# A change to a kernel

A Trainium2 kernel in Tile. Each change is traced through the code before it is run; then its result is given, and at the end why.

## The inputs

From the reference program:

~~~python
D_MODEL = 1024
BATCH = 1
SEQ = 1024
DEPTH = 2
N_MIXERS = 2
Q_BLOCK = 128
EPS = 1e-6
POS_OFFSET_MAX = 4096
MLA_HEADS = 16
MLA_NOPE = 64
MLA_ROPE = 32
MLA_V = 64
MLA_Q_RANK = 384
MLA_KV_RANK = 256
ROPE_BASE = 10000.0
MLA_GATE = MLA_HEADS * MLA_V
MLA_IN = MLA_Q_RANK + MLA_KV_RANK + MLA_ROPE + MLA_GATE
DIFF_HD = 64
DIFF_HEADS = D_MODEL // (2 * DIFF_HD)
DIFF_W = DIFF_HEADS * 2 * DIFF_HD
DIFF_IN = 4 * DIFF_W
N_MLA = (DEPTH + 1) // 2
N_DIFF = DEPTH // 2
kernel_name = "hybrid_mla_diffattn_adaln_encoder"
_drawn_inputs = setup_inputs
def setup_inputs(seed: int = 0) -> dict:
    key = jax.random.key(seed)
    ks = jax.random.split(key, 24)
    f32 = jnp.float32
    D = D_MODEL
    def nrm(k, shape, fan_in):
        return jax.random.normal(k, shape, f32) * (fan_in ** -0.5)
    def gain(k, shape):
        return 1.0 + 0.02 * jax.random.normal(k, shape, f32)
    x = jax.random.normal(ks[0], (BATCH, SEQ, D), f32)
    c = jax.random.normal(ks[1], (BATCH, D), f32)
    offs = jax.random.randint(ks[2], (BATCH, 1), 0, POS_OFFSET_MAX, dtype=jnp.int32)
    positions = (offs + jnp.arange(SEQ, dtype=jnp.int32)[None, :]).astype(jnp.int32)
    return {
        "x": x,
        "c": c,
        "positions": positions,
        "ada_w": nrm(ks[3], (DEPTH, D, 3 * D), D),
        "ada_b": 0.02 * jax.random.normal(ks[4], (DEPTH, 3 * D), f32),
        "norm_g": gain(ks[5], (DEPTH, D)),
        "mla_w_in": nrm(ks[6], (N_MLA, D, MLA_IN), D),
        "mla_q_norm_g": gain(ks[7], (N_MLA, MLA_Q_RANK)),
        "mla_w_q_up": nrm(ks[8], (N_MLA, MLA_Q_RANK, MLA_HEADS * (MLA_NOPE + MLA_ROPE)), MLA_Q_RANK),
        "mla_kv_norm_g": gain(ks[9], (N_MLA, MLA_KV_RANK)),
        "mla_w_kv_up": nrm(ks[10], (N_MLA, MLA_KV_RANK, MLA_HEADS * (MLA_NOPE + MLA_V)), MLA_KV_RANK),
        "mla_w_o": nrm(ks[11], (N_MLA, MLA_GATE, D), MLA_GATE),
        "diff_w_in": nrm(ks[12], (N_DIFF, D, DIFF_IN), D),
        "diff_lq1": 0.1 * jax.random.normal(ks[13], (N_DIFF, DIFF_HD), f32),
        "diff_lk1": 0.1 * jax.random.normal(ks[14], (N_DIFF, DIFF_HD), f32),
        "diff_lq2": 0.1 * jax.random.normal(ks[15], (N_DIFF, DIFF_HD), f32),
        "diff_lk2": 0.1 * jax.random.normal(ks[16], (N_DIFF, DIFF_HD), f32),
        "diff_head_g": gain(ks[17], (N_DIFF, 2 * DIFF_HD)),
        "diff_w_o": nrm(ks[18], (N_DIFF, DIFF_W, D), DIFF_W),
        "final_g": gain(ks[19], (D,)),
    }
def setup_inputs(seed=0):
    import zlib
    import numpy as np
    out = dict(_drawn_inputs(seed))
    spreads = {}
    factors = {'ada_b': 2.768,
     'norm_g': 5.533,
     'mla_q_norm_g': 8.0,
     'mla_kv_norm_g': 8.0,
     'diff_lq1': 3.784,
     'diff_lk1': 5.814,
     'diff_lq2': 3.726,
     'diff_lk2': 5.218,
     'diff_head_g': 8.0,
     'final_g': 2.822}
    for name, (base, spread) in spreads.items():
        noise = np.random.default_rng([zlib.crc32(name.encode()), seed]).standard_normal(out[name].shape)
        drawn = base * np.exp(spread * noise) if base else spread * noise
        out[name] = __import__('jax').numpy.asarray(drawn.astype(out[name].dtype))
    for name, factor in factors.items():
        out[name] = (out[name] * factor).astype(out[name].dtype)
    return out
~~~

## The kernel

This version passes the check below. Parts that the changes do not touch are left out, as marked.

~~~python
import math
from contextlib import ExitStack
import concourse.bass as bass
import concourse.tile as tile
from concourse import mybir
from concourse.masks import make_identity
F32 = mybir.dt.float32
F32R = mybir.dt.float32r
I32 = mybir.dt.int32
AF = mybir.ActivationFunctionType
ALU = mybir.AluOpType
AX = mybir.AxisListType
PSUM = bass.MemoryType.PSUM
DRAM = bass.MemoryType.DRAM
P = 128
D = 1024
# ... lines 17 to 19 left out
QR, KVR, ROPE = 384, 256, 32
LAT = QR + KVR + ROPE
H0, NOPE, HV = 16, 64, 64
QK0 = NOPE + ROPE
# ... lines 24 to 38 left out
    for _ in range(7):
# ... lines 40 to 45 left out
def body(tc, x, c, positions, ada_w, ada_b, norm_g, mla_w_in, mla_q_norm_g, mla_w_q_up,
         mla_kv_norm_g, mla_w_kv_up, mla_w_o, diff_w_in, diff_lq1, diff_lk1, diff_lq2,
         diff_lk2, diff_head_g, diff_w_o, final_g, out, dbg=None):
    nc = tc.nc
    ctx = ExitStack()
    with ctx:
# ... lines 52 to 54 left out
        psp = ctx.enter_context(tc.tile_pool(name="ps", bufs=2, space=PSUM))
# ... lines 56 to 61 left out
        def page(shape=(P, D), dt=F32, name="pg"):
            return pgp.tile(list(shape), dt, tag="pg", name=nm(name))
        def S_():
            return psp.tile([P, 2, 512], F32, tag="S", name=nm("S"))
# ... lines 66 to 68 left out
            return psp.tile([P, 512], F32, tag="A", name=nm("A"))
        def cl(n, tag, bufs=2, dt=F32):
            return col.tile([P, n], dt, tag=tag, bufs=bufs, name=nm(tag))
        def cst(shape, name, dt=F32):
            return const.tile(list(shape), dt, name=name)
        V, A, G, T = nc.vector, nc.scalar, nc.gpsimd, nc.tensor
# ... lines 75 to 82 left out
        def lo(eng, o, i, h):
            (V if eng == "V" else G).tensor_tensor(o, i, f(h), op=ALU.subtract)
        def rsqrt_steps(v, y, t):
# ... lines 86 to 89 left out
            for _ in range(3):
# ... lines 91 to 94 left out
                V.scalar_tensor_tensor(y, t, 1.5, y, op0=ALU.add, op1=ALU.mult)
                yield 1
        def rsqrt(v, n):
            y, t = cl(n, f"rsy{n}"), cl(n, f"rst{n}")
            for _ in rsqrt_steps(v, y, t):
# ... lines 100 to 107 left out
        class Rows:
            def __init__(self, name):
                self.name = name
                self.t = {}
            def alloc(self, hf, js=range(4)):
                for j in js:
                    for z in range(2):
                        self.t[z, hf, j] = page((P, 2, 512), F32R, self.name)
            def half(self, z, k, hf):
                return self.t[z, hf, k // 2][:, k % 2, :]
            def tile(self, z, k, st):
                return self.half(z, k, st // 4)[:, (st % 4) * P:(st % 4 + 1) * P]
# ... lines 120 to 125 stand in the diff
        pi = page((P, 3, P), I32, "scratch")
        prow, pint = pi[0:8, 0], pi[0:8, 1:3]
        cT, colsT, posT = cst([P, 8], "cT"), cst([P, 72], "colsT"), cst([P, 24], "posT")
        gq, gkv = colsT[:, 64:67], colsT[:, 67:69]
# ... lines 130 to 139 left out
        def small_columns():
            A.activation(ce, crow, AF.Tanh, scale=0.5)
            V.tensor_scalar(ce, ce, 0.5, 0.5, op0=ALU.mult, op1=ALU.add)
            V.tensor_tensor(ce, ce, crow, op=ALU.mult)
            tp = T_()
            T.transpose(tp[:, 0:8], ce, ident[0:8, 0:8])
            V.tensor_copy(cT, tp[:, 0:8])
            tp = T_()
            T.transpose(tp[:, 0:69], rows[0:69, :], ident[0:69, 0:69])
            V.tensor_copy(colsT[:, 0:69], tp[:, 0:69])
            V.tensor_scalar(pint[:, 0, :], prow, 16, None, op0=ALU.arith_shift_right)
            V.tensor_scalar(pint[:, 1, :], prow, 65535, None, op0=ALU.bitwise_and)
            V.tensor_copy(pfl[:, 0, :], prow)
            V.tensor_copy(pfl[:, 1:3, :], pint)
            tp = T_()
            for j in range(3):
                T.transpose(tp[:, j * 8:j * 8 + 8], pfl[:, j, :], ident[0:8, 0:8])
            V.tensor_copy(posT, tp[:, 0:24])
# ... lines 158 to 164 stand in the diff
                (V if e == "V" else G).tensor_scalar(src[j], src[j], r[:, j:j + 1], 1.0, op0=ALU.mult, op1=ALU.mult)
        def transpose4(xn, kt):
            tp = T_()
            for j in range(4):
# ... lines 169 to 182 stand in the diff
                tp = T_()
                for i in range(4):
                    T.transpose(tp[:, i * P:(i + 1) * P], acc[:, (4 * j + i) * P:(4 * j + i + 1) * P], ident)
                V.tensor_reduce(red[:, part, 4 * j:4 * j + 4], tp.rearrange("p (a b) -> p a b", b=P),
                                axis=AX.X, op=ALU.add)
        def ada_cols(layer, res):
            red = cst([P, 2, 8], f"ada{layer}")
            for part in range(2):
                for acc in ada_acc(layer, part):
                    yield
                ada_red(acc, red, part)
            b, a = red[:, 0, :], red[:, 1, :]
            V.tensor_tensor(red.rearrange("p a b -> p (a b)"), red.rearrange("p a b -> p (a b)"), ab[layer], op=ALU.add)
            V.scalar_tensor_tensor(a, a, 1.0, ng[layer], op0=ALU.add, op1=ALU.mult)
            res += [a, b]
            yield
        def ada_gate(layer, res):
            for acc in ada_acc(layer, 2):
                yield
            g = page(name="gate")
            nc.sync.dma_start(g[0:1, :], ada_b[layer:layer + 1, 2 * D:3 * D])
            V.tensor_tensor(acc[0:1, :], acc[0:1, :], g[0:1, :], op=ALU.add)
            for j in range(2):
                tp = A_()
                T.matmul(tp, ones, acc[:, j * 512:(j + 1) * 512], start=True, stop=True)
# ... lines 208 to 220 stand in the diff
            return (lambda k, s: tiles[k // kn][0][:, k % kn, s]), (lambda k, s: tiles[k // kn][1][:, k % kn, s])
        def silu_of(ps, o, n):
            e = page(name="sig")[:, 0:n]
# ... lines 224 to 232 stand in the diff
            return h_, l_
        def o_split(oT, og, hf, k):
            src = og[k][:, hf * 512:(hf + 1) * 512]
            hi("A", oT.half(0, k, hf), src)
            lo("V", oT.half(1, k, hf), src, oT.half(0, k, hf))
        def out_mm(ps, st, oT, wo, ks):
            for n in range(2):
                cn = slice(n * 512, (n + 1) * 512)
                for k in ks:
                    T.matmul(ps[:, n], oT.tile(0, k, st), wo[k][0][:, cn], start=k == 0, stop=False)
                    T.matmul(ps[:, n], oT.tile(0, k, st), wo[k][1][:, cn], start=False, stop=False)
                    T.matmul(ps[:, n], oT.tile(1, k, st), wo[k][0][:, cn], start=False, stop=k == 7)
        def project_out(st, oT, wo, gate, res, o, ps=None):
            if ps is None:
                ps = S_()
                out_mm(ps, st, oT, wo, range(8))
            V.tensor_tensor(o, ps.rearrange("p a b -> p (a b)"), gate, op=ALU.mult)
            G.tensor_tensor(o, o, res, op=ALU.add)
        def pump(g, n=1):
            for _ in range(n):
                if next(g, 0) == 0:
                    return
        NL = LAT // 2
        xt = []
        for st in range(8):
            t = page(name="x")
            nc.sync.dma_start(t, x[0, st * P:(st + 1) * P, :])
# ... lines 260 to 273 stand in the diff
            u = (k * 2 + n) * 2 + z
            if u // 3 == len(wlp):
                wlp.append(page((P, 3, NL), F32R, "wlp"))
            return wlp[u // 3][:, u % 3, :]
        ab0 = cst([P, 2, 8], "ab0")
        hT = Rows("hT")
        acc3 = [S_(), S_(), (A_(), A_())]
        half = lambda ps, n: (ps[n][:, 0:NL] if isinstance(ps, tuple) else ps[:, n, 0:NL])
        def lat_mm(ps, st, ks):
            for n in range(2):
                for k in ks:
                    o = half(ps, n)
# ... lines 286 to 311 stand in the diff
            tp = T_()
            for i in range(4):
                T.transpose(tp[:, i * P:(i + 1) * P], acc[:, i // 2, (i % 2) * P:(i % 2 + 1) * P], ident)
            cs = slice(2 * c, 2 * c + 2)
            V.tensor_reduce(ab0[:, :, cs], tp.rearrange("p (q a b) -> p q a b", q=2, b=P), axis=AX.X, op=ALU.add)
            V.tensor_tensor(ab0[:, :, cs], ab0[:, :, cs], ab[0].rearrange("p (a b) -> p a b", b=8)[:, :, cs], op=ALU.add)
            V.scalar_tensor_tensor(ab0[:, 1, cs], ab0[:, 1, cs], 1.0, ng[0][:, cs], op0=ALU.add, op1=ALU.mult)
            for hf in range(2):
                hT.alloc(hf, (c,))
                for kt in (2 * c, 2 * c + 1):
                    sl = slice(hf * 512, (hf + 1) * 512)
# ... lines 323 to 335 stand in the diff
        ang, inv = tr[:, 0], tr[:, 4, 0]
        for i, v in enumerate(INV_FREQ):
            G.memset(inv[:, i:i + 1], v)
        V.tensor_tensor(ang, posT[:, 0:8].unsqueeze(2).to_broadcast([P, 8, 16]),
                        inv.unsqueeze(1).to_broadcast([P, 8, 16]), op=ALU.mult)
        trig = []
        for i, off in enumerate((0.25, 0.0)):
            kk, r = tr[:, 3], tr[:, 1 + i]
            V.tensor_scalar(kk, ang, 0.5 / math.pi, off, op0=ALU.mult, op1=ALU.add)
            V.tensor_scalar(kk, kk, ROUND, None, op0=ALU.add)
            V.tensor_scalar(kk, kk, ROUND, None, op0=ALU.subtract)
            src = ang
            for p in two_pi_parts():
                V.scalar_tensor_tensor(r, kk, -p, src, op0=ALU.mult, op1=ALU.add)
                src = r
            if off:
                V.tensor_scalar(r, r, 0.5 * math.pi, None, op0=ALU.add)
            V.tensor_scalar(r, r, 3.1415925, -3.1415925, op0=ALU.min, op1=ALU.max)
# ... lines 354 to 363 stand in the diff
                ps = acc3[st]
            else:
                ps = S_()
                lat_mm(ps, st, range(8))
            t = page((P, LAT), name="lat")
            if isinstance(ps, tuple):
                for n in range(2):
# ... lines 371 to 380 stand in the diff
            G.tensor_tensor(tmp[:, 0:16], x1, cc, op=ALU.mult)
            G.tensor_tensor(tmp[:, 16:32], x2, sn, op=ALU.mult)
            G.tensor_tensor(tmp[:, 32:48], x1, sn, op=ALU.mult)
            G.tensor_tensor(tmp[:, 48:64], x2, cc, op=ALU.mult)
            G.tensor_tensor(krs[:, j, 0:16], tmp[:, 0:16], tmp[:, 16:32], op=ALU.subtract)
            G.tensor_tensor(krs[:, j, 16:32], tmp[:, 32:48], tmp[:, 48:64], op=ALU.add)
        def lat_norm(hf):
            lat, sq, sk, krs = lats[hf]
            ms = cl(8, "msl")
            V.tensor_scalar(ms[:, 0:4], sq, 1.0 / QR, EPS, op0=ALU.mult, op1=ALU.add)
            V.tensor_scalar(ms[:, 4:8], sk, 1.0 / KVR, EPS, op0=ALU.mult, op1=ALU.add)
            r = rsqrt(ms, 8)
            for j in range(4):
                G.tensor_scalar(lat[j][:, 0:QR], lat[j][:, 0:QR], r[:, j:j + 1], 1.0, op0=ALU.mult, op1=ALU.mult)
                G.tensor_scalar(lat[j][:, QR:QR + KVR], lat[j][:, QR:QR + KVR], r[:, 4 + j:5 + j], 1.0, op0=ALU.mult, op1=ALU.mult)
# ... lines 396 to 407 stand in the diff
        def gate_tile(w):
            wh, wlo = w
            o = page(name="og")
            al = slice(0, P)
            ps = S_()
            for hf in range(2):
                mm3(ps[:, hf], range(8), lambda k: wh(k, al), lambda k: wlo(k, al),
                    lambda k: hT.half(0, k, hf), lambda k: hT.half(1, k, hf))
            silu_of(ps.rearrange("p a b -> p (a b)"), o, D)
            og.append(o)
        def trig_T():
            res = []
            for src in (cosA, sinA):
                dst, rep = page(name="trigT"), page((P, 8, 8, 16), name="rep")
                for st in range(8):
                    V.tensor_scalar(rep[:, st], src[:, st].unsqueeze(1).to_broadcast([P, 8, 16]), SC0, None, op0=ALU.mult)
                for hf in range(2):
# ... lines 425 to 427 left out
                    A.activation(dst[:, hf * 512:(hf + 1) * 512], tp, AF.Copy)
                res.append(dst)
            return res
        RD = drp.tile([2, H0, ROPE, D], F32R, name="RD")
        def rope_weights(g):
            rwh, rwl = page((P, 3, 2, 8, 16), F32R, "rwh"), page((P, 3, 2, 8, 16), F32R, "rwl")
            for pr in range(4):
                h0 = g * 8 + 2 * pr
                raw = page((P, 3, 2, QK0), name="qraw")
                nc.sync.dma_start(raw.rearrange("p a b c -> p a (b c)"),
                                  mla_w_q_up[0, :, h0 * QK0:(h0 + 2) * QK0].rearrange("(j p) n -> p j n", p=P))
                for X in range(2):
                    s_ = raw[:, :, :, NOPE + X * 16:NOPE + X * 16 + 16]
                    d_ = slice(2 * pr, 2 * pr + 2)
                    hi("P", rwh[:, :, X, d_, :], s_)
                    lo("P", rwl[:, :, X, d_, :], s_, rwh[:, :, X, d_, :])
            w_ = lambda t, k, X: t[:, k, X].rearrange("p a b -> p (a b)")
            return (lambda k, X: w_(rwh, k, X)), (lambda k, X: w_(rwl, k, X))
        def rope_half(g, w, hf):
            sl = slice(hf * 512, (hf + 1) * 512)
            px = []
            for X in range(2):
                ps = A_()
                mm3(ps, range(3), lambda k: w[0](k, X), lambda k: w[1](k, X),
                    lambda k: latH[k][:, sl], lambda k: latL[k][:, sl])
                px.append(ps)
            m, m2 = page((P, 2, 512), name="rm"), page((P, 2, 512), name="rm")
            rh, rl = page((P, 2, 512), F32R, "rh"), page((P, 2, 512), F32R, "rl")
            V.tensor_tensor(m[:, 0], px[0], cosT[:, sl], op=ALU.mult)
            V.tensor_tensor(m[:, 1], px[0], sinT[:, sl], op=ALU.mult)
            V.tensor_tensor(m2[:, 0], px[1], sinT[:, sl], op=ALU.mult)
            V.tensor_tensor(m2[:, 1], px[1], cosT[:, sl], op=ALU.mult)
            G.tensor_tensor(m[:, 0], m[:, 0], m2[:, 0], op=ALU.subtract)
            G.tensor_tensor(m[:, 1], m[:, 1], m2[:, 1], op=ALU.add)
            hi("A", rh, m)
            lo("P", rl, m, rh)
# ... lines 464 to 488 stand in the diff
            elif m in (1, 4):
                rw = rope_weights(m // 4)
            elif m in (2, 3, 5, 6):
                g, hf = divmod(m - 2 - (m > 4), 2)
                rope_half(g, rw, hf)
            if m == 4:
                pump(ada, 99)
# ... lines 496 to 511 stand in the diff
                for i in range(4):
                    Vt[4 * qd + i] = page((P, 8, P), F32R, "V2")
            ps = A_()
            for j in range(2):
                st = 2 * s2 + j
                sl = slice(st * P, (st + 1) * P)
                mm3(ps[:, j * 256:(j + 1) * 256], range(2), lambda k: latH[3 + k][:, sl],
                    lambda k: latL[3 + k][:, sl], lambda k: w[:, 0, k], lambda k: w[:, 1, k])
            pv = ps.rearrange("p (a b c) -> p a b c", a=2, b=4)
            for i in range(4):
                t = Vt[4 * qd + i]
                h_, l_ = t[:, 2 * s2:2 * s2 + 2, 0:64], t[:, 2 * s2:2 * s2 + 2, 64:128]
# ... lines 524 to 530 stand in the diff
                              mla_w_q_up[0, :, h0 * QK0:(h0 + 2) * QK0].rearrange("(j p) n -> p j n", p=P))
# ... lines 532 to 541 stand in the diff
        def q_half(pr, qw, hf):
            ps = A_()
            mm3(ps, range(3), lambda k: qw(0, k), lambda k: qw(1, k),
                lambda k: latH[k][:, hf * 512:(hf + 1) * 512], lambda k: latL[k][:, hf * 512:(hf + 1) * 512])
            for i in range(2):
                h = 2 * pr + i
                q = Qt[h, hf] = page((QK0, 2, 512), F32R, "Q")
                for z in range(2):
                    nc.sync.dma_start(f(q[NOPE:QK0, z]), f(RD[z, h, :, hf * 512:(hf + 1) * 512]))
                src = ps[i * 64:(i + 1) * 64, :]
                A.activation(q[0:64, 0], src, AF.Copy, scale=SC0)
                V.scalar_tensor_tensor(q[0:64, 1], src, SC0, f(q[0:64, 0]), op0=ALU.mult, op1=ALU.subtract)
        def k_half(pr, kw, hf):
            sl = slice(hf * 512, (hf + 1) * 512)
            ps = A_()
            mm3(ps, range(2), lambda k: kw(0, k), lambda k: kw(1, k), lambda k: latH[3 + k][:, sl], lambda k: latL[3 + k][:, sl])
            for i in range(2):
                b = (2 * pr + i) % 3
                src = ps[i * 64:(i + 1) * 64, :]
                hi("A", Kh[b][0:64, sl], src)
                V.tensor_tensor(Kl[b][0:64, sl], src, f(Kh[b][0:64, sl]), op=ALU.subtract)
        def transpose_unit(p, pth, ptl, j, n):
            tp = T_()
            for i in range(4):
                kt = 4 * n + i
                T.transpose(tp[:, i * P:(i + 1) * P], p[:, kt * P:(kt + 1) * P], ident)
            return tp
        def split_unit(tp, pth, ptl, j, n):
            src = tp.rearrange("p (a b) -> p a b", b=P)
# ... lines 571 to 573 left out
        class Unit0:
            def __init__(self, u):
                self.h, self.qt = divmod(u, 8)
            def scores(self):
                q = Qt[self.h, self.qt // 4]
                b = self.h % 3
                sl = slice((self.qt % 4) * P, (self.qt % 4 + 1) * P)
                self.ps = S_()
                for n in range(2):
                    kn = slice(n * 512, (n + 1) * 512)
# ... lines 584 to 595 left out
        class Chunk:
# ... lines 597 to 600 left out
            def split(self, unit, tps, between=lambda: None):
                for n in range(2):
                    if n:
                        between()
                    if unit.qt % 2 == 0:
                        self.h[n], self.l[n] = page((P, 4, 256), F32R, "pth"), page((P, 4, 256), F32R, "ptl")
                    split_unit(tps[n], self.h, self.l, unit.qt % 2, n)
        def pv0(h, ch):
            v = Vt[h]
            ps = A_()[:, 0:256]
            for kt in range(8):
                T.matmul(ps, v[:, kt, :], ch.h[kt // 4][:, kt % 4, :], start=kt == 0, stop=False)
                T.matmul(ps, v[:, kt, :], ch.l[kt // 4][:, kt % 4, :], start=False, stop=kt == 7)
            return ps
        def out0(h, qc, ps):
            r = slice((h % 2) * 64, (h % 2) * 64 + 64)
            ro = slice(64 - (h % 2) * 64, 128 - (h % 2) * 64)
            sl = slice(qc * 256, (qc + 1) * 256)
            t = cl(256, "ot")
            A.activation(t[r, :], ps[ro, :], AF.Copy)
            V.tensor_tensor(t[r, :], ps[r, :], t[r, :], op=ALU.add)
            G.tensor_tensor(og[h // 2][r, sl], t[r, :], og[h // 2][r, sl], op=ALU.mult)
        fill = {}
        def at(step, fn):
            fill.setdefault(step, []).append(fn)
# ... lines 626 to 634 stand in the diff
                else:
# ... lines 636 to 646 stand in the diff
            nc.sync.dma_start(f(Kh[i][NOPE:QK0, :]), f(Kh[0][NOPE:QK0, :]))
            nc.sync.dma_start(f(Kl[i][NOPE:QK0, :]), f(Kl[0][NOPE:QK0, :]))
        for hf in range(2):
            k_half(0, kw, hf)
        for hf in range(2):
            q_half(0, qw, hf)
        for i in range(4):
            v_rows(0, i)
        NU = 8 * H0
# ... lines 656 to 667 stand in the diff
        with tc.manual_schedule(engines=MAN):
            for u in range(-2, NU + 2):
                if u + 2 < NU:
                    units[u + 2].scores()
                if 0 <= u + 1 < NU:
# ... lines 673 to 677 left out
                if 0 <= u < NU:
                    tps = chunks[u // 2].transposes(units[u])
                if u + 2 < NU:
                    units[u + 2].maximum()
                if 0 <= u < NU:
# ... lines 683 to 687 left out
        X1 = drp.tile([D, D], F32, name="X1")
        VD = drp.tile([2, D, D], F32R, name="VD")
        GD = drp.tile([D, D], F32, name="GD")
        QD = drp.tile([H1, 2, P, D], F32R, name="QD")
        KD = drp.tile([H1, 2, P, D], F32R, name="KD")
        hT = Rows("hT")
# ... lines 694 to 710 left out
        def v_unit(cq, s2, w):
# ... lines 712 to 716 left out
            src = ps.rearrange("p (a b) -> p a b", b=256)
# ... lines 718 to 746 left out
        def load1(h):
# ... lines 748 to 760 left out
            for z in range(2):
                t = page((P, 8, P), F32R, "Vd")
                nc.sync.dma_start(f(t), f(VD[z, :, h * P:(h + 1) * P]).rearrange("(j p) n -> p j n", p=P))
                v.append(t)
# ... lines 765 to 768 left out
        o_split(oT, og, 0, 7)
        res = res_tile(x[0], 0)
        x1 = []
        oT.alloc(1)
        for st in range(4):
            rn = res_tile(x[0], st + 1)
            x1.append(out_rows0(st, res))
            res = rn
            for k in (2 * st, 2 * st + 1):
                o_split(oT, og, 1, k)
        xn = x1
        norm_rows(xn, "P")
        x1 = []
        for st in range(4, 8):
            rn = res_tile(x[0], st + 1) if st < 7 else None
            x1.append(out_rows0(st, res))
            res = rn
# ... lines 786 to 805 stand in the diff
            elif i < 12:
                pr, is_q = divmod(i - 4, 2)
                for h in (2 * pr, 2 * pr + 1):
                    qk_unit(QD if is_q else KD, h, w, is_q)
                pump(gg, 2)
# ... lines 811 to 813 left out
            if i == 10:
                hg = page((P, P), name="hg")
                nc.sync.dma_start(hg, diff_head_g[0:1, :].to_broadcast([P, P]))
                G.tensor_scalar(hg, hg, 1.0 - LINIT, 1.0, op0=ALU.mult, op1=ALU.mult)
            if i == 1:
# ... lines 819 to 822 left out
                lsum = cst([1, 2], "lsum")
# ... lines 824 to 826 left out
                V.tensor_reduce(lsum, ltmp, axis=AX.X, op=ALU.add)
                A.activation(lsum, lsum, AF.Exp)
                nlam1 = cst([1, 1], "nlam1")
# ... lines 830 to 844 left out
            if 2 <= i < 10:
                qt = i - 2
# ... lines 847 to 854 left out
        class Unit1:
# ... lines 856 to 859 left out
            def scores(self, c_):
                qq, k1, k2 = heads[self.h][0:3]
                sl = slice(self.qt * P, (self.qt + 1) * P)
                ps = self.ps[c_] = S_()
                for n in range(2):
                    kn = slice(n * 512, (n + 1) * 512)
                    T.matmul(ps[:, n], qq[c_][:, sl], k1[c_][:, kn], start=True, stop=False)
                    T.matmul(ps[:, n], qq[c_][:, sl], k2[c_][:, kn], start=False, stop=True)
            def maximum(self, c_):
# ... lines 869 to 871 left out
                V.tensor_tensor_reduce(out=p, in0=pf, in1=dist[self.qt], op0=ALU.subtract, op1=ALU.max,
                                       scale=1.0, scalar=-3.0e38, accum_out=m)
# ... lines 874 to 877 left out
            def exp(self, c_):
# ... lines 879 to 881 left out
                A.activation(p, p, AF.Exp, bias=self.m[c_],
                             scale=2.0 ** -(self.h + 1),
                             accum_out=L0[self.h][:, self.qt:self.qt + 1] if c_ == 0 else self.l1)
            def ratio(self):
                l1 = self.l1
                V.reciprocal(l1, l1)
                nxt = units[self.u + 1] if self.u + 1 < NU else None
                if nxt:
                    nxt.neg(0)
                V.scalar_tensor_tensor(l1, L0[self.h][:, self.qt:self.qt + 1], nlam, l1, op0=ALU.mult, op1=ALU.mult)
            def combine(self):
                p0, p1 = self.p
                G.tensor_scalar(p1, p1, self.l1, 1.0, op0=ALU.mult, op1=ALU.mult)
                G.tensor_tensor(p0, p0, p1, op=ALU.add)
                self.p = p0
        def pv1(acc, h, ch, n):
            v = heads[h][3]
            ps = acc[:, 0:256]
# ... lines 900 to 904 left out
        def out1(h, qc, t):
            tp = A_()
            for j in range(2):
                T.transpose(tp[:, j * P:(j + 1) * P], t[:, j * P:(j + 1) * P], ident)
# ... lines 909 to 916 stand in the diff
            V.tensor_tensor(ms, l0, l0, op=ALU.mult)
            yield 1
            V.tensor_scalar(ss, ss, 1.0 / P, None, op0=ALU.mult)
            yield 1
            V.scalar_tensor_tensor(ms, ms, EPS, ss, op0=ALU.mult, op1=ALU.add)
            yield 1
            yield from rsqrt_steps(ms, y, t)
            for qt in range(8):
                V.scalar_tensor_tensor(o[:, qt], o[:, qt], y[:, qt:qt + 1], g[:, qt], op0=ALU.mult, op1=ALU.mult)
                if qt % 2:
                    yield 1
        def finish1b(h):
            o = O1[h]
            ot = page(name="ogT")
            for n in range(2):
                tp = A_()
                for i in range(4):
                    T.transpose(tp[:, i * P:(i + 1) * P], o[:, 4 * n + i], ident)
# ... lines 935 to 941 stand in the diff
        with tc.manual_schedule(engines=MAN):
            fin = iter(())
            for u in range(-3, NU + 4):
                if 0 <= u + 2 < NU:
                    units[u + 2].maximum(0)
                if 0 <= u + 1 < NU:
# ... lines 948 to 950 left out
                if 0 <= u + 2 < NU:
                    units[u + 2].maximum(1)
                    units[u + 2].exp(0)
                pump(fin)
                if u % 8 == 4 and u // 8 + 1 < H1:
                    heads[u // 8 + 1] = load1(u // 8 + 1)
                if 2 <= u < NU + 2:
                    ch = u // 2 - 1
                    if u % 2 == 0:
                        acc = A_()
                    pv1(acc, ch // 4, chunks[ch], u % 2)
                if 0 <= u < NU:
                    tps = chunks[u // 2].transposes(units[u])
                if 0 <= u + 3 < NU:
                    if (u + 3) % 8 == 0:
                        h = (u + 3) // 8
                        O1[h], SS[h], L0[h] = page((P, 8, P), name="o"), cl(8, "oss", 3), cl(8, "l0", 3)
                    units[u + 3].scores(0)
                    units[u + 3].scores(1)
                if 0 <= u + 1 < NU:
                    units[u + 1].combine()
                pump(fin)
                if 0 <= u < NU:
                    chunks[u // 2].split(units[u], tps, lambda: pump(fin))
                if 0 <= u + 2 < NU:
                    units[u + 2].exp(1)
                if 4 <= u < NU + 4 and u % 2 == 0:
                    ch = u // 2 - 2
                    out1(ch // 4, ch % 4, t)
                if 2 <= u < NU + 2 and u % 2 == 1:
                    t = cl(256, "ot")
                    A.activation(t, acc[:, 0:256], AF.Copy)
                if u >= 10 and u % 8 == 2:
                    fin = finish1(u // 8 - 1)
# ... lines 985 to 992 stand in the diff
        fg = page(name="fg")
        nc.sync.dma_start(fg, final_g.unsqueeze(0).to_broadcast([P, D]))
        part = [S_(), S_()]
        for st in range(2):
            out_mm(part[st], st, oT, wo, range(7))
        for _ in fin:
            pass
        finish1b(7)
        o_split(oT, og, 0, 7)
        for st in range(2):
            out_mm(part[st], st, oT, wo, (7,))
        oT.alloc(1)
        for k in range(8):
            o_split(oT, og, 1, k)
# ... lines 1007 to 1017 stand in the diff
            nc.sync.dma_start(out[0, st * P:(st + 1) * P, :], o)
INS=['x','c','positions','ada_w','ada_b','norm_g','mla_w_in','mla_q_norm_g','mla_w_q_up','mla_kv_norm_g','mla_w_kv_up','mla_w_o','diff_w_in','diff_lq1','diff_lk1','diff_lq2','diff_lk2','diff_head_g','diff_w_o','final_g']
def kernel(**inputs):
# ... lines 1021 to 1025 left out
    nc = bacc.Bacc("TRN2", target_bir_lowering=False, num_devices=1)
    arrays, args = {}, []
    for name in INS:
        a = np.ascontiguousarray(inputs[name])
# ... lines 1030 to 1036 stand in the diff
~~~

## The check

Each version is built for the chip and then run in the instruction-level simulator with its race detector on. The run must end, and the outputs must be finite and agree with the reference within bounds. A version can fail by a data race, a semaphore race, a deadlock, NaN or inf, wrong values, a read of memory that it has not written, or a refusal by the build. The simulator fills memory that was never written with NaN and refuses most reads of bytes that still belong to an earlier tile. Tile gives a tile its slot at its first write; tiles of one tag take their slots in the order in which the code first writes them, while other ready work may be reordered; a deadlock over slots is found when the kernel is built.

## Change 1, to the kernel above

~~~diff
--- before.py
+++ after.py
@@ -120,6 +120,7 @@
         ident = cst([P, P], "ident")
         make_identity(nc, ident)
         ones = cst([P, P], "ones")
+        junk = cst([P, D], "junk", mybir.dt.bfloat16)
         G.memset(ones, 1.0)
         sc = page((P, 8, P), name="scratch")
         crow, ce, rows, pfl = sc[0:8, 0], sc[0:8, 1], sc[0:72, 2], sc[0:8, 3:6]
@@ -158,7 +159,7 @@
         def norm_rows(src, e):
             ss, ms = cl(4, "ss"), cl(4, "ms")
             for j in range(4):
-                A.activation(page(name="junk"), src[j], AF.Square, accum_out=ss[:, j:j + 1])
+                A.activation(junk, src[j], AF.Square, accum_out=ss[:, j:j + 1])
             V.tensor_scalar(ms, ss, 1.0 / D, EPS, op0=ALU.mult, op1=ALU.add)
             r = rsqrt(ms, 4)
             for j in range(4):
@@ -169,14 +170,20 @@
                 T.transpose(tp[:, j * P:(j + 1) * P], xn[j][:, kt * P:(kt + 1) * P], ident)
             return tp
         def ada_acc(layer, part):
+            def load(k):
+                w = page(name="adaw")
+                nc.sync.dma_start(w, ada_w[layer, k * P:(k + 1) * P, part * D:(part + 1) * D])
+                return w
+            w = load(0)
+            yield w
             acc = page(name="acc")
             for k in range(8):
-                w = page(name="adaw")
-                nc.sync.dma_start(w, ada_w[layer, k * P:(k + 1) * P, part * D:(part + 1) * D])
+                wn = load(k + 1) if k < 7 else None
                 if k == 0:
                     V.tensor_scalar(acc, w, cT[:, 0:1], None, op0=ALU.mult)
                 else:
                     V.scalar_tensor_tensor(acc, w, cT[:, k:k + 1], acc, op0=ALU.mult, op1=ALU.add)
+                w = wn
                 yield acc
         def ada_red(acc, red, part):
             for j in range(2):
@@ -208,13 +215,19 @@
                 A.activation(g[:, j * 512:(j + 1) * 512], tp, AF.Copy)
             res.append(g)
             yield
-        def wcols(w, c0, n):
-            tiles = []
+        def wload(w, c0, n):
             kn = D // n
+            raws = []
             for kk in range(8 // kn):
                 raw = page((P, kn, n), name="wraw")
                 nc.sync.dma_start(raw, w[kk * kn * P:(kk + 1) * kn * P, c0:c0 + n].rearrange("(j p) n -> p j n", p=P))
-                h_, l_ = page((P, kn, n), F32R, "wh"), page((P, kn, n), F32R, "wl")
+                raws.append(raw)
+            return raws, kn
+        def wsplit(raws, kn):
+            tiles = []
+            for raw in raws:
+                shape = (P, kn, D // kn)
+                h_, l_ = page(shape, F32R, "wh"), page(shape, F32R, "wl")
                 hi("V", h_, raw)
                 lo("P", l_, raw, h_)
                 tiles.append((h_, l_))
@@ -224,9 +237,11 @@
             A.activation(e, ps, AF.Tanh, scale=0.5)
             G.tensor_scalar(e, e, 0.5, 0.5, op0=ALU.mult, op1=ALU.add)
             V.tensor_tensor(o, ps, e, op=ALU.mult)
-        def wo_tile(w, k, e):
+        def wo_load(w, k):
             raw = page(name="woraw")
             nc.sync.dma_start(raw, w[k * P:(k + 1) * P, :])
+            return raw
+        def wo_split(raw, e):
             h_, l_ = page(dt=F32R, name="woh"), page(dt=F32R, name="wol")
             hi(e, h_, raw)
             lo("P", l_, raw, h_)
@@ -260,14 +275,15 @@
             xt.append(t)
             if st == 3:
                 small_loads()
-        xnT = [page(name="xnT") for _ in range(8)]
+        small_columns()
         for hf in range(2):
-            xn = xt[4 * hf:4 * hf + 4]
-            norm_rows(xn, "V")
+            norm_rows(xt[4 * hf:4 * hf + 4], "V")
+        xnT = []
+        for hf in range(2):
             for kt in range(8):
-                A.activation(xnT[kt][:, hf * 512:(hf + 1) * 512], transpose4(xn, kt), AF.Copy)
-            if hf == 0:
-                small_columns()
+                if hf == 0:
+                    xnT.append(page(name="xnT"))
+                A.activation(xnT[kt][:, hf * 512:(hf + 1) * 512], transpose4(xt[4 * hf:4 * hf + 4], kt), AF.Copy)
         ab1, gate0, gate1 = [], [], []
         wlp = []
         def wlat(k, n, z):
@@ -286,26 +302,30 @@
                     T.matmul(o, hT.tile(0, k, st), wlat(k, n, 0), start=k == 0, stop=False)
                     T.matmul(o, hT.tile(0, k, st), wlat(k, n, 1), start=False, stop=False)
                     T.matmul(o, hT.tile(1, k, st), wlat(k, n, 0), start=False, stop=k == 7)
-        def ada_part(c):
-            acc = page((P, 2, 256), name="acc")
+        def ada_load(c):
+            ws = []
             for kk in range(2):
-                ws = []
                 for part in (0, 1):
                     w = page((P, 4, 256), name="adaw")
                     nc.sync.dma_start(w, ada_w[0, kk * 512:(kk + 1) * 512, part * D + c * 256:part * D + (c + 1) * 256]
                                       .rearrange("(j p) n -> p j n", p=P))
                     ws.append(w)
-                for i in range(4):
-                    k = 4 * kk + i
-                    for part in (0, 1):
-                        w, a = ws[part][:, i], acc[:, part]
-                        if k == 0:
-                            V.tensor_scalar(a, w, cT[:, 0:1], None, op0=ALU.mult)
-                        else:
-                            V.scalar_tensor_tensor(a, w, cT[:, k:k + 1], a, op0=ALU.mult, op1=ALU.add)
             for kt in (2 * c, 2 * c + 1):
                 w = page((P, 2, NL), name="wlat")
                 nc.sync.dma_start(w.rearrange("p a b -> p (a b)"), mla_w_in[0, kt * P:(kt + 1) * P, 0:LAT])
+                ws.append(w)
+            return ws
+        def ada_part(c, ws):
+            acc = page((P, 2, 256), name="acc")
+            for k in range(8):
+                for part in (0, 1):
+                    w, a = ws[2 * (k // 4) + part][:, k % 4], acc[:, part]
+                    if k == 0:
+                        V.tensor_scalar(a, w, cT[:, 0:1], None, op0=ALU.mult)
+                    else:
+                        V.scalar_tensor_tensor(a, w, cT[:, k:k + 1], a, op0=ALU.mult, op1=ALU.add)
+            for kt in (2 * c, 2 * c + 1):
+                w = ws[4 + kt - 2 * c]
                 for n in range(2):
                     hi("A", wlat(kt, n, 0), w[:, n])
                     lo("P", wlat(kt, n, 1), w[:, n], wlat(kt, n, 0))
@@ -323,13 +343,16 @@
                     t = page((P, 512), name="ht")
                     a, b = ab0[:, 1, kt:kt + 1], ab0[:, 0, kt:kt + 1]
                     A.activation(hT.half(0, kt, hf), xnT[kt][:, sl], AF.Identity, scale=a, bias=b)
-                    G.tensor_scalar(t, xnT[kt][:, sl], a, b, op0=ALU.mult, op1=ALU.add)
-                    lo("V", hT.half(1, kt, hf), t, hT.half(0, kt, hf))
-        ada_part(0)
-        for c_ in range(1, 4):
-            ada_part(c_)
-            for st in range(3):
-                lat_mm(acc3[st], st, (2 * c_ - 2, 2 * c_ - 1))
+                    A.activation(t, xnT[kt][:, sl], AF.Identity, scale=a, bias=b)
+                    lo("P" if kt % 2 else "V", hT.half(1, kt, hf), t, hT.half(0, kt, hf))
+        ws = [ada_load(0), ada_load(1)]
+        for c_ in range(4):
+            ada_part(c_, ws[c_])
+            if c_ + 2 < 4:
+                ws.append(ada_load(c_ + 2))
+            if c_:
+                for st in range(3):
+                    lat_mm(acc3[st], st, (2 * c_ - 2, 2 * c_ - 1))
         for st in range(3):
             lat_mm(acc3[st], st, (6, 7))
         tr = page((P, 5, 8, 16), name="trig")
@@ -354,10 +377,10 @@
             A.activation(r, r, AF.Sin)
             trig.append(r)
         cosA, sinA = trig
-        latH, latL, lats = [], [], {}
+        latH, latL, Kh, Kl, lats = [], [], [], [], {}
         def latents(st):
-            if st % 4 == 0:
-                lats[st // 4] = [], cl(4, "ssq"), cl(4, "ssk"), cl(128, "krs").rearrange("p (a b) -> p a b", b=32)
+            if st // 4 not in lats:
+                lats[st // 4] = [None] * 4, cl(4, "ssq"), cl(4, "ssk"), cl(128, "krs").rearrange("p (a b) -> p a b", b=32)
             lat, sq, sk, krs = lats[st // 4]
             j = st % 4
             if st < 3:
@@ -371,10 +394,9 @@
                     V.tensor_copy(t[:, n * NL:(n + 1) * NL], half(ps, n))
             else:
                 V.tensor_copy(t.rearrange("p (a b) -> p a b", b=NL), ps[:, :, 0:NL])
-            jk = page((P, QR), name="junk")
-            A.activation(jk, t[:, 0:QR], AF.Square, accum_out=sq[:, j:j + 1])
-            A.activation(jk[:, 0:KVR], t[:, QR:QR + KVR], AF.Square, accum_out=sk[:, j:j + 1])
-            lat.append(t)
+            A.activation(junk[:, 0:QR], t[:, 0:QR], AF.Square, accum_out=sq[:, j:j + 1])
+            A.activation(junk[:, 0:KVR], t[:, QR:QR + KVR], AF.Square, accum_out=sk[:, j:j + 1])
+            lat[j] = t
             x1, x2 = t[:, QR + KVR:QR + KVR + 16], t[:, QR + KVR + 16:LAT]
             cc, sn = cosA[:, st], sinA[:, st]
             tmp = cl(64, "krt")
@@ -396,12 +418,18 @@
             sl = slice(hf * 512, (hf + 1) * 512)
             for i in range(5):
                 tp = transpose4(lat, i)
+                if hf == 0:
+                    latH.append(page(dt=F32R, name="latH"))
+                    latL.append(page(dt=F32R, name="latL"))
                 g = gq[:, i:i + 1] if i < 3 else gkv[:, i - 3:i - 2]
                 A.activation(latH[i][:, sl], tp, AF.Copy, scale=g)
                 V.scalar_tensor_tensor(latL[i][:, sl], tp, g, f(latH[i][:, sl]), op0=ALU.mult, op1=ALU.subtract)
             tp = T_()
             for j in range(4):
                 T.transpose(tp[0:ROPE, j * P:(j + 1) * P], krs[:, j, :], ident)
+            if hf == 0:
+                Kh.append(page((QK0, D), F32R, "Kh"))
+                Kl.append(page((QK0, D), F32R, "Kl"))
             hi("A", Kh[0][NOPE:QK0, sl], tp[0:ROPE, :])
             V.tensor_tensor(Kl[0][NOPE:QK0, sl], tp[0:ROPE, :], f(Kh[0][NOPE:QK0, sl]), op=ALU.subtract)
         og = []
@@ -464,25 +492,22 @@
             for z, t in ((0, rh), (1, rl)):
                 for X in range(2):
                     nc.sync.dma_start(f(RD[z, g * 8:(g + 1) * 8, X * 16:(X + 1) * 16, sl]), f(t[:, X, :]))
-        gcols = lambda m: wcols(mla_w_in[0], LAT + m * P, P)
-        for st in range(4):
+        gload = lambda m: wload(mla_w_in[0], LAT + m * P, P) if m < 8 else None
+        for st in range(6):
             latents(st)
-        latH += [page(dt=F32R, name="latH") for _ in range(5)]
-        latL += [page(dt=F32R, name="latL") for _ in range(5)]
-        Kh, Kl = [page((QK0, D), F32R, "Kh")], [page((QK0, D), F32R, "Kl")]
-        for st in range(4, 6):
-            latents(st)
+        raws = [gload(0), gload(1)]
         lat_norm(0)
         for st in range(6, 8):
             latents(st)
-        w = gcols(0)
+        w = wsplit(*raws[0])
         ada = ada_cols(1, ab1)
         rw = None
         for m in range(8):
-            wn = gcols(m + 1) if m + 1 < 8 else None
+            raws.append(gload(m + 2))
+            pump(ada, 4)
+            wn = wsplit(*raws[m + 1]) if m + 1 < 8 else None
             gate_tile(w)
             w = wn
-            pump(ada, 4)
             if m == 0:
                 lat_norm(1)
                 cosT, sinT = trig_T()
@@ -496,16 +521,18 @@
         A1, B1 = ab1
         Vt = {}
         Vw = {}
-        def v_weights(qd):
+        def v_load(qd):
             raw = page((P, 2, 4, P), name="vraw")
             nc.sync.dma_start(raw.rearrange("p a b c -> p a (b c)"),
                               mla_w_kv_up[0, :, qd * 512:(qd + 1) * 512].rearrange("(j p) n -> p j n", p=P))
+            return raw
+        def v_split(raw):
             w = page((P, 2, 2, 256), F32R, "vw")
             for k in range(2):
                 o = lambda z: w[:, z, k].rearrange("p (a b) -> p a b", b=64)
                 hi("P", o(0), raw[:, k, :, 64:128])
                 lo("P", o(1), raw[:, k, :, 64:128], o(0))
-            Vw[qd] = w
+            return w
         def v_rows(qd, s2):
             w = Vw[qd]
             if s2 == 0:
@@ -524,7 +551,7 @@
                 hi("A", h_, pv[:, :, i])
                 V.tensor_tensor(l_, pv[:, :, i], f(h_), op=ALU.subtract)
         Qt = {}
-        def qk_weights(pr):
+        def qk_load(pr):
             h0 = 2 * pr
             raw = page((P, 3, 2, QK0), name="qraw")
             nc.sync.dma_start(raw.rearrange("p a b c -> p a (b c)"),
@@ -532,10 +559,12 @@
             kraw = page((P, 2, 2, P), name="kraw")
             nc.sync.dma_start(kraw.rearrange("p a b c -> p a (b c)"),
                               mla_w_kv_up[0, :, h0 * P:(h0 + 2) * P].rearrange("(j p) n -> p j n", p=P))
+            return raw, kraw
+        def qk_split(raw, kraw):
             qw = page((P, 2, 3, 2, 64), F32R, "qw")
-            kw = page((P, 2, 2, 2, 64), F32R, "kw")
             hi("P", qw[:, 0], raw[:, :, :, 0:64])
             lo("P", qw[:, 1], raw[:, :, :, 0:64], qw[:, 0])
+            kw = page((P, 2, 2, 2, 64), F32R, "kw")
             hi("P", kw[:, 0], kraw[:, :, :, 0:64])
             lo("P", kw[:, 1], kraw[:, :, :, 0:64], kw[:, 0])
             return (lambda z, k: qw[:, z, k].rearrange("p a b -> p (a b)")), (lambda z, k: kw[:, z, k].rearrange("p a b -> p (a b)"))
@@ -626,9 +655,8 @@
         W0 = {}
         for pr in range(1, H0 // 2):
             b = 16 * (pr - 1)
-            def load(pr=pr):
-                W0[pr] = qk_weights(pr)
-            at(b + 4, load)
+            at(b + 3, lambda pr=pr: W0.update({pr: qk_load(pr)}))
+            at(b + 5, lambda pr=pr: W0.update({pr: qk_split(*W0[pr])}))
             for i, (which, hf) in enumerate((("k", 0), ("k", 1), ("q", 0), ("q", 1))):
                 if which == "k":
                     at(b + 7 + 2 * i, lambda pr=pr, hf=hf: k_half(pr, W0[pr][1], hf))
@@ -636,11 +664,13 @@
                     at(b + 7 + 2 * i, lambda pr=pr, hf=hf: q_half(pr, W0[pr][0], hf))
         for qd in range(1, H0 // 4):
             b = 32 * qd - 16
-            at(b - 1, lambda qd=qd: v_weights(qd))
+            at(b - 3, lambda qd=qd: Vw.update({qd: v_load(qd)}))
+            at(b - 1, lambda qd=qd: Vw.update({qd: v_split(Vw[qd])}))
             for i, s in enumerate((1, 3, 5, 15)):
                 at(b + s, lambda qd=qd, i=i: v_rows(qd, i))
-        v_weights(0)
-        qw, kw = qk_weights(0)
+        vw, qkw = v_load(0), qk_load(0)
+        qw, kw = qk_split(*qkw)
+        Vw[0] = v_split(vw)
         for i in (1, 2):
             Kh.append(page((QK0, D), F32R, "Kh"))
             Kl.append(page((QK0, D), F32R, "Kl"))
@@ -656,12 +686,13 @@
         units = [Unit0(u) for u in range(NU)]
         chunks = [Chunk() for _ in range(NU // 2)]
         MAN = {mybir.EngineType.Activation, mybir.EngineType.DVE, mybir.EngineType.Pool}
-        wo, oT = [], Rows("oT")
+        wo, wor, oT = [], [], Rows("oT")
         gg = ada_gate(0, gate0)
-        for i in range(9):
-            at(NU - 20 + i, lambda: pump(gg))
+        for i in range(11):
+            at(NU - 19 + i, lambda: pump(gg))
         for k in range(8):
-            at(NU - 16 + 2 * k, lambda k=k: wo.append(wo_tile(mla_w_o[0], k, "A")))
+            at(NU - 16 + 2 * k, lambda k=k: wor.append(wo_load(mla_w_o[0], k)))
+            at(NU - 15 + 2 * k, lambda k=k: wo.append(wo_split(wor[k], "A")))
         at(NU - 4, lambda: oT.alloc(0))
         for k in range(7):
             at(NU - 4 + k // 2, lambda k=k: o_split(oT, og, 0, k))
@@ -786,20 +817,24 @@
             if st == 4:
                 h1_half(xn, 0)
         cols = [(2 * D + i * 256) for i in range(4)] + [i * 256 for pr in range(4) for i in (4 + pr, pr)] + [(3 * D + i * 256) for i in range(4)]
-        wc = lambda i: wcols(diff_w_in[0], cols[i], 256) if i < 16 else None
-        w = wc(0)
+        wc = lambda i: wload(diff_w_in[0], cols[i], 256) if i < 16 else None
+        wr = wc(0)
+        w = wsplit(*wr)
+        wr = wc(1)
         xn = x1
         norm_rows(xn, "P")
         v_unit(0, 0, w)
         v_unit(0, 1, w)
         h1_half(xn, 1)
-        wn = wc(1)
+        wn = wsplit(*wr)
+        wr = wc(2)
         for s2 in (2, 3):
             v_unit(0, s2, w)
         gg = ada_gate(1, gate1)
         hg = None
         for i in range(1, 16):
-            w, wn = wn, wc(i + 1)
+            w, wn = wn, wsplit(*wr) if wr else None
+            wr = wc(i + 2)
             if i < 4:
                 for s2 in range(4):
                     v_unit(i, s2, w)
@@ -909,8 +944,7 @@
             A.activation(O1[h][:, 2 * qc:2 * qc + 2, :], tp[:, 0:256].rearrange("p (a b) -> p a b", b=P), AF.Copy)
             for j in range(2):
                 qt = 2 * qc + j
-                jk = cl(128, "ojk")
-                A.activation(jk, tp[:, j * P:(j + 1) * P], AF.Square, accum_out=SS[h][:, qt:qt + 1])
+                A.activation(junk[:, 0:P], tp[:, j * P:(j + 1) * P], AF.Square, accum_out=SS[h][:, qt:qt + 1])
         def finish1(h):
             ss, l0, o, g = SS[h], L0[h], O1[h], heads[h][4]
             ms, t, y = cl(8, "oms"), cl(8, "ort"), cl(8, "ory")
@@ -935,7 +969,7 @@
                 A.activation(ot[:, n * 512:(n + 1) * 512], tp, AF.Copy)
             og.append(ot)
         og, O1, SS, L0 = [], {}, {}, {}
-        wo, oT = [], Rows("oT")
+        wo, wor, oT = [], [], Rows("oT")
         NU = 8 * H1
         units = [Unit1(u) for u in range(NU)]
         chunks = [Chunk() for _ in range(NU // 2)]
@@ -985,8 +1019,10 @@
                 if u >= 8 and u % 8 == 1 and u > 9:
                     pump(fin, 99)
                     finish1b(u // 8 - 2)
-                if u >= NU - 8 and u < NU:
-                    wo.append(wo_tile(diff_w_o[0], u - NU + 8, "A"))
+                if NU - 8 <= u < NU:
+                    wor.append(wo_load(diff_w_o[0], u - NU + 8))
+                if NU - 7 <= u < NU + 1:
+                    wo.append(wo_split(wor[u - NU + 7], "A"))
         oT.alloc(0)
         for k in range(7):
             o_split(oT, og, 0, k)
@@ -1007,11 +1043,11 @@
         res = res_tile(X1, 0)
         for st in range(8):
             rn = res_tile(X1, st + 1) if st < 7 else None
-            o, jk = page(name="x2"), page(name="jk")
+            o = page(name="x2")
             project_out(st, oT, wo, gate1[0], res, o, part[st] if st < 2 else None)
             res = rn
             ss = cl(1, "fss")
-            A.activation(jk, o, AF.Square, accum_out=ss)
+            A.activation(junk, o, AF.Square, accum_out=ss)
             V.tensor_scalar(ss, ss, 1.0 / D, EPS, op0=ALU.mult, op1=ALU.add)
             r = rsqrt(ss, 1)
             V.scalar_tensor_tensor(o, o, r, fg, op0=ALU.mult, op1=ALU.mult)
@@ -1030,7 +1066,7 @@
         arrays[f"in_{name}_dram"] = a
         args.append(nc.dram_tensor(f"in_{name}_dram", a.shape, mybir.dt.from_np(a.dtype), kind="ExternalInput").ap())
     args.append(nc.dram_tensor("out_0_dram", (1,1024,1024), mybir.dt.float32, kind="ExternalOutput").ap())
-    with tile.TileContext(nc) as tc:
+    with tile.TileContext(nc, schedule_with_timeline_sim=True) as tc:
         body(tc, *args)
     r = run_bass_kernel_spmd(nc, [arrays], core_ids=[0])
     return r.results[0]["out_0_dram"]
~~~

### Trace

1. The diff, hunk by hunk.
 - `junk`: const [P, 1024] bf16. It replaces the scratch outputs of the Square activations: page "junk", `jk`, and the `ojk` column tag.
 - `ada_acc`: loads one `adaw` ahead and adds one yield.
 - `wcols` becomes `wload` + `wsplit`; `wo_tile` becomes `wo_load` + `wo_split`.
 - Start: `small_columns()` moves before the norms; both norms run before the transposes; `xnT` pages are made lazily.
 - `ada_part` becomes `ada_load` (six pages) + `ada_part`, two sets ahead.
 - `t` in the hT split moves from G to ScalarE; its `lo` alternates between G and V.
 - `latents`/`lat_norm`: `lats` is indexed, and `latH`, `latL`, `Kh`, `Kl` are appended when hf is 0.
 - Gate loop: raw weights two ahead, `pump(ada, 4)` before `gate_tile`.
 - `v_weights` and `qk_weights` are split in two, with new `at` steps.
 - `gg` pumps 11 times from NU-19; `wor` lists are added; the diff-layer weight pipeline has three stages.
 - `schedule_with_timeline_sim=True`.

2. `junk`. Is the shared buffer a race? Every writer is `A.activation(junk..., AF.Square, accum_out=...)`, and nothing reads it. The Trainium skill gives ScalarE a strict FIFO queue, all writers are on that engine, and Tile tracks the write-after-write pairs of a tile. Shapes: `junk` against `src[j]` [P,1024]; `junk[:, 0:QR]` against 384; `junk[:, 0:KVR]` against 256; `junk[:, 0:P]` against 128. Each matches. The destination is SBUF, so the 4-byte rule for PSUM writes does not apply.

3. Does bf16 output spoil the sum? `ss`, `sq`, `sk`, `SS[h]` and `fss` are F32 columns. The Trainium skill says the accumulator adds the fp32 results along the free dimension, so the output dtype is not in the sum. Space: +2048 bytes, minus `ojk` at 128*4*2 = 1024 bytes. Growth is 1 KiB and the total cannot be formed, since the pool sizes are in left-out lines.

4. `ada_acc` yields. Trips: `w=load(0)`, yield w; k=0 loads 1, writes `acc` from w0; k=3 loads 4, uses w3; k=7 sets `wn=None`, uses w7. There are nine yields, the last being `acc`, so `ada_red(acc, ...)` gets the right tile. `ada_cols` has 9+9+1 = 19 yields. Pumps of 4 for m=0..4 give 20, and `pump(ada, 99)` at m=4 finishes before `A1, B1 = ab1`. `pump` tests `== 0`; the yields are None, so it does not stop early.

5. `ada_gate(0)`: nine yields from the accumulation; the tenth `next` does the matmul and `res.append(g)`. Eleven pumps run at NU-19..NU-9, so the gate exists at NU-10. `ada_gate(1)` gets 2 pumps for i=4..11, which is 16. Enough.

6. Start. `small_loads()` is called at st==3, before `small_columns()`, so `cT`, `colsT` and `posT` have their loads. `xnT[kt]` is appended at hf 0 and its second half written at hf 1, so every column is written before `hT` reads `xnT[kt][:, sl]`.

7. `ada_load` indices. `ws` order: kk0 part0, kk0 part1, kk1 part0, kk1 part1, wlat 2c, wlat 2c+1. k=0 part 1 reads ws[1]; k=5 part 0 reads ws[2][:,1], which is row block 5; k=7 part 1 reads ws[3][:,3]. `ws[4 + kt - 2*c]` gives 4 and 5. The list reaches index 3 before c_=3: c_=0 appends 2, c_=1 appends 3. `lat_mm` reads (0,1) at c_=1 and (4,5) at c_=3, with (6,7) after.

8. Do 12 preloaded pages deadlock "pg"? At c=0: xnT 8, ws 12, acc 1, wlp 3, hT 4, about 29. At c=2: xnT 4, ws 12, acc 1, wlp 8, earlier hT 8, about 33; ws[2] is then finished before hT of part 2 is first written. At c=3: xnT 2, ws 6, acc 1, wlp 11, hT 16, about 36. The attention loop holds more: latH/latL 10, K 6, og 8, V up to 6, Q up to 5, plus weights, probabilities and pth/ptl, above 40. That closes it as far as printed lines go; the `pg` count is left out.

9. The hT split: `t` now comes from the same Identity, scale and bias as `hT.half(0, ...)`, in fp32. G's `lo` reads two SBUF pages, no PSUM, so GpSimd is legal.

10. Latents. `lats[st // 4]` is made once at st 0 and st 4, and `lat[j]` filled for j=0..3 before each `lat_norm`. `latH[i]` is appended in order i=0..4 and `Kh[0]` at hf 0; hf 1 writes the other half; later `Kh.append` makes indices 1 and 2. Live pages inside `lat_norm(0)`: hT 16, wlp 11, trig 1, lat 6, raws 2, plus latH/latL as they come, up to 46. The raws add two. lat 0-3 free once the transposes finish, whose T_ buffers recycle as latH/latL are written; the total stays near that of step 8's loop.

11. Gate loop. `raws` holds 0..m+2 after the append; `raws[m+1]` exists. At m=6 the append is None, and `wn` is split from raws[7]; m=7 gives None. `wsplit` shapes: kn=8 gives (P,8,128), kn=4 gives (P,4,256), equal to the raws. Pages at m=3: 16+10+2+4+2+2+4+1+2+2 = 45. At m=6, with no raw and ada finished: 16+10+2+7+2+2+4+2 = 45, which the old order also held.

12. Attention fills. pr=1: load at 3, split at 5, k_half at 7 and 9, q_half at 11 and 13. The split replaces the `W0` pair by lambdas before first use. qd=1: load 13, split 15, `v_rows` 17. The raw page is held two steps longer, but the peak at 15 (raw plus `vw`) is as before. `wor[k]` is loaded at NU-16+2k and split at NU-15+2k; k=7 splits at NU-1, a step `o_split` for k=6 already uses.

13. Diff layer. i=1: w = split of 1, wn = split of 2, wr = load 3. i=14: wn = split of 15, wr None. i=15: the conditional gives None. The conditional binds only to the second tuple item. The last loop loads at NU-8..NU-1 and splits index 0..7 at NU-7..NU; the loop runs to NU+3, so `wo` is full before `out_mm`.

14. `schedule_with_timeline_sim=True` alters only ordering of ready work; dependencies still come from Tile. The Trainium skill does not say more.

15. Weighing: no access was found that lacks a writer, an index or an order. The riskiest new access is the extra weight pages held early in tag "pg"; steps 8 and 11 close it against the larger unchanged peak, with the pool size unseen. Next is `junk`, closed by Tile's tracking of its write-after-write pairs and, for the sums, by its fp32 `accum_out`. The forecast is a pass, with slot deadlock the main residue.

Verdict before the run: it passes the check (chance of passing: 80 in 100).

### Result

The version passed the check.

## Why change 1 passed

A near version deadlocked:

~~~text
DeadlockException: Deadlock detected!
Tile S_129_745 (needed by I-746, InstMatmult from kernel.py::302) is waiting for a slot of tag 'S' of pool 'ps' (bufs=2); all of that tag's slots are held by S_46_277, S_47_278.
If the tiles on a line above must be live at the same time, raise bufs= for their tag or give some of them another tag.
  line 1072, in kernel: with tile.TileContext(nc, schedule_with_timeline_sim=True) as tc:
~~~

From that version to this one:

~~~diff
--- before.py
+++ after.py
@@ -494,9 +494,6 @@
                     nc.sync.dma_start(f(RD[z, g * 8:(g + 1) * 8, X * 16:(X + 1) * 16, sl]), f(t[:, X, :]))
         gload = lambda m: wload(mla_w_in[0], LAT + m * P, P) if m < 8 else None
-        for st in range(3, 6):
+        for st in range(6):
             latents(st)
-            if st == 3:
-                for j in range(3):
-                    latents(j)
         raws = [gload(0), gload(1)]
         lat_norm(0)
~~~

The place that the near version broke is the two-slot PSUM tag `S`, with `bufs=2`. `acc3 = [S_(), S_(), (A_(), A_())]` takes both slots. They come free only when `latents(0)` and `latents(1)` copy the sums out through `V.tensor_copy`. `latents(3)` takes the other branch, `ps = S_()` and `lat_mm(ps, st, range(8))`, and needs a third tile.

In the passing version `for st in range(6): latents(st)` puts both copies before that request. The near version ran `latents(3)` first. The message says `S_129_745`, needed by a matmul, waits while `S_46_277` and `S_47_278` hold every slot; these are likely the `latents(3)` tile and the first two of `acc3`.

The later copies could not simply be moved ahead. Each writes `t = page((P, LAT), name="lat")`, and all pages share tag `pg`, whose tiles are first written in code order. The page of `latents(3)` comes first and waits for the matmul, so the pages of `latents(0)` and `latents(1)` wait behind it, and the slots never free. That last link is inferred; the message names only the `S` wait.

The deciding rule is first writes in code order and a slot held until its readers are done; the first part comes from the stated check, not a skill page.

On a chip. No chip run of this version is shown, and a pass in the simulator leaves that open.

The trace in hindsight. The forecast was right. The pass was carried by step 10's check of `lats`, `latH` and `Kh`, and by steps 8 and 11 on tag `pg`. Those two rest on the left-out pool size, which the trace admits. The trace never counted tag `S`: two slots, both held by `acc3` until `latents(0)` and `latents(1)`. Step 10 treats the `st` order, which change 1 keeps at 0 to 7, only through `lat[j]`, so the one place shown to break was not closed. Step 14 on `schedule_with_timeline_sim=True` was a guess. The result settles the open doubt about `pg` slots for this build.

To carry over. When a change reorders or re-indexes calls that evacuate long-lived PSUM tiles, count the slots of that PSUM tag and check that each evacuation precedes the request that needs its slot, including the order of first writes in the tag its destinations share.
